# A change to a kernel

A Trainium2 kernel in raw Bass. Each change is traced through the code before it is run; then its result is given, and at the end why.

## The inputs

From the reference program:

~~~python
D_MODEL = 1024
BATCH = 1
SEQ = 256
DEPTH = 1
CONV_CH = D_MODEL
CONV_WIDTH = 31
N_HEADS = 16
HEAD_DIM = 64
ATTN_DIM = N_HEADS * HEAD_DIM
DILATION_GROUPS = ((128, 1), (512, 4), (2048, 16))
ATTN_BLOCK = 128
D_FF = 2816
FFN_CONV_WIDTH = 3
EPS = 1e-6
SPLITS = (2 * CONV_CH, 2 * CONV_CH + ATTN_DIM, 2 * CONV_CH + 2 * ATTN_DIM, 2 * CONV_CH + 3 * ATTN_DIM)
IN_COLS = 2 * CONV_CH + 3 * ATTN_DIM + 2 * D_MODEL
MLA_HEADS = 8
MLA_NOPE_DIM = 64
MLA_ROPE_DIM = 32
MLA_QK_DIM = MLA_NOPE_DIM + MLA_ROPE_DIM
MLA_V_DIM = 64
MLA_WIDTH = MLA_HEADS * MLA_V_DIM
MLA_Q_RANK = 384
MLA_KV_RANK = 256
ROPE_THETA = 10000.0
Q_BLOCK = 128
GLA_HEADS = 4
GLA_DV = D_MODEL // 2
GLA_DK = GLA_DV // 2
GLA_HEAD_K = GLA_DK // GLA_HEADS
GLA_HEAD_V = GLA_DV // GLA_HEADS
GLA_GATE_RANK = 16
GLA_GATE_TAU = 16.0
GLA_CHUNK = 64
D_FF_2 = -(-8 * D_MODEL // (3 * 256)) * 256
NORM_EPS = 1e-6
D_IN = sum(IN_SIZES)
_drawn_inputs = setup_inputs
def setup_inputs(seed=0):
    out = dict(first_inputs(seed))
    for name, value in second_inputs(seed + 1).items():
        if name != "x":
            out[name + "_2"] = value
    return out
def setup_inputs(seed=0):
    import zlib
    import numpy as np
    out = dict(_drawn_inputs(seed))
    spreads = {}
    factors = {'gate_b': 8.0,
     'conv_b': 2.963,
     'q_norm_g': 3.24,
     'k_norm_g': 2.852,
     'ffn_conv_b': 3.359,
     'ln_mix_2': 4.66,
     'mla_norm_cq_2': 8.0,
     'mla_norm_ckv_2': 8.0,
     'gla_b_gate_2': 5.179,
     'gla_norm_2': 8.0,
     'ln_ffn_2': 13.862,
     'final_norm_2': 8.072}
    for name, (base, spread) in spreads.items():
        noise = np.random.default_rng([zlib.crc32(name.encode()), seed]).standard_normal(out[name].shape)
        drawn = base * np.exp(spread * noise) if base else spread * noise
        out[name] = __import__('jax').numpy.asarray(drawn.astype(out[name].dtype))
    for name, factor in factors.items():
        out[name] = (out[name] * factor).astype(out[name].dtype)
    return out
~~~

## The kernel

This version passes the check below. Parts that the changes do not touch are left out, as marked.

~~~python
from contextlib import ExitStack
import numpy as np
import concourse.bass as bass
from concourse import mybir
F32 = mybir.dt.float32
F32R = mybir.dt.float32r
I32 = mybir.dt.int32
ALU = mybir.AluOpType
ACT = mybir.ActivationFunctionType
P = 128
S = 256
D = 1024
KD = D // P
FT = 22
NH = 16
MH = 8
# ... lines 17 to 21 left out
NB = 5
# ... lines 23 to 26 left out
TWO_PI = 2.0 * np.pi
# ... lines 28 to 30 left out
PI_F = 3.1415925
MAGIC = 12582912.0
LEVELS = (0, 32, 16, 8, 4, 2, 1)
def rng(a, n=P):
    return list(range(a, a + n))
def stream_jobs():
    jobs = []
    def add(key, name, cols, kt):
        jobs.append((key, name, cols, kt))
# ... lines 40 to 60 left out
    kr = 640
    for i in range(3):
        add(("cq", i), "w_in_2", rng(i * P), KD)
    for i in range(2):
        add(("ckv", i), "w_in_2", rng(384 + i * P), KD)
    add(("kr", 0), "w_in_2", rng(kr, 32) + rng(kr + 16, 16) + rng(kr, 16) + rng(1696, 16) * 4, KD)
    for i in range(2):
        add(("gq", i), "w_in_2", rng(672 + i * P), KD)
# ... lines 69 to 80 stand in the diff
    for i in range(4):
        add(("og", i), "w_in_2", rng(1712 + i * P), KD)
    for i in range(16):
        add(("g2", i), "w_in_2", rng(2224 + i * P), KD)
# ... lines 85 to 97 left out
    at, out = 0, []
    for key, name, cols, kt in stream_jobs():
        w = len(cols) // P
        at += -at % w
        out.append((key, name, cols, kt, at))
        at += kt * w
    return out, -(-at // CB)
# ... lines 105 to 111 stand in the diff
        out[n] = at
        at += w
    return out, at
BEHIND = (("uv", 1), ("ckv", 0), ("fu", 1))
def milestones():
    placed, _ = place_jobs()
    where, final = {}, {}
    for key, _, cols, kt, at in placed:
        w = len(cols) // P
        where[key] = (kt, at, w)
# ... lines 122 to 124 left out
    for key, (kt, at, w) in where.items():
# ... lines 126 to 138 left out
    beside = [{}, {}]
# ... lines 140 to 178 left out
            out[what][k] = total
            total += step(k, n)
    return out
def sq_slot(inst, i):
# ... lines 183 to 189 stand in the diff
    left, out = list(jobs), []
    for n in range(heads + 5):
        many = 1 + (len(left) > heads + 5 - n)
        out.append(left[:many])
        left = left[many:]
    return out
def two_blocks(nc, ws, x, vecs, pos, w_gate2, tabs, masks, out):
    V, NV = vec_at()
    _, n_chunks = place_jobs()
    WHERE, ENDS, USED, BLOCKS = milestones()
# ... lines 200 to 204 left out
        kt, at, w = WHERE[key]
# ... lines 206 to 208 left out
    with ExitStack() as st:
        def sem(name):
            return st.enter_context(nc.semaphore(name))
        def sb(c, name, shape, dt=F32):
            return c.enter_context(nc.sbuf_tensor(name, shape, dt))
# ... lines 214 to 219 left out
        vc = sb(st, "vc", [P, NV])
        hb = sb(st, "hb", [P, 16])
        cw5 = sb(st, "cw5", [P, 31 * 8])
        qg8 = sb(st, "qg8", [P, 1])
        cg5 = sb(st, "cg5", [P, 8])
# ... lines 225 to 231 stand in the diff
        sq = sb(st, "sq", [P, NSQ, S])
        sqa = sb(st, "sqa", [P, 2, S])
        with ExitStack() as c:
# ... lines 235 to 250 left out
        with ExitStack() as c:
            fx = sb(c, "fx", [P, FT, 2, S], F32R)
            ug = sb(c, "ug", [P, NB, S])
# ... lines 254 to 266 stand in the diff
            gq = sb(c, "gq", [P, 2, S])
            gk = sb(c, "gk", [P, 2, S])
            og = sb(c, "og", [P, 4, S])
            glr = sb(c, "glr", [P, S])
# ... lines 271 to 275 left out
            kd = sb(c, "kd", [P, 2, S])
            gs = sb(c, "gs", [P, 3, 2, P])
            ebl = sb(c, "ebl", [P, 2, 4])
# ... lines 279 to 286 stand in the diff
        sT2 = eb[:, :, :].rearrange("p a s -> p (a s)")[:, 0:768].rearrange("p (a s) -> p a s", a=2)
        sP2 = att[:, :, :].rearrange("p a s -> p (a s)")[:, 0:1152].rearrange("p (a s) -> p a s", a=3)
        gx, ge = eb[:, 0, :], eb[:, 1, :]
# ... lines 290 to 298 left out
        def vec(name, i=0):
            return vc[:, V[name] + i:V[name] + i + 1]
# ... lines 301 to 303 left out
        CX = pairs(cx, 5)
        MX = CX + pairs(mh3, 3)
        s_x = [sem("s_x0"), sem("s_x1")]
        s_vc, s_wg2, s_caus, s_msk, s_pos, s_out = (sem(n) for n in (
            "s_vc", "s_wg2", "s_caus", "s_msk", "s_pos", "s_out"))
        s_raw = [sem(f"s_raw{i}") for i in range(NRAW)]
        s_tb = [sem(f"s_tb{i}") for i in range(3)]
        s_hi, s_lov, s_log, s_mm = sem("s_hi"), sem("s_lov"), sem("s_log"), sem("s_mm")
        s_bank = [sem(f"s_bank{i}") for i in range(8)]
        s_con, s_cst = sem("s_con"), sem("s_cst")
        s_sq, s_add, s_sum, s_rms, s_nt, s_nhi, s_nlv, s_nlg = (sem(n) for n in (
            "s_sq", "s_add", "s_sum", "s_rms", "s_nt", "s_nhi", "s_nlv", "s_nlg"))
        s_xgh, s_xgl = sem("s_xgh"), sem("s_xgl")
        s_tapv, s_prod, s_tapg = sem("s_tapv"), sem("s_prod"), sem("s_tapg")
        s_hsq, s_hsum, s_hr, s_hsc = sem("s_hsq"), sem("s_hsum"), sem("s_hr"), sem("s_hsc")
        s_sc, s_max, s_exp, s_rec, s_nrm, s_tr, s_pv, s_ohi = (
            [sem(f"{n}{a}") for a in range(2)] for n in ("s_sc", "s_max", "s_exp", "s_rec", "s_nrm", "s_tr", "s_pv", "s_ohi"))
        s_ca, s_ctanh, s_cg, s_chi, s_clo = (sem(n) for n in ("s_ca", "s_ctanh", "s_cg", "s_chi", "s_clo"))
        s_mix, s_mixh, s_mixl = ([sem(f"{n}{a}") for a in range(2)] for n in ("s_mix", "s_mixh", "s_mixl"))
# ... lines 323 to 330 stand in the diff
            "s_gsq", "s_gsm", "s_gr", "s_ogt", "s_gn", "s_gg", "s_gph", "s_gpv", "s_gpg"))
        s_ov, s_og, s_oa = sem("s_ov"), sem("s_og"), sem("s_oa")
        FROM = norm_counts()
# ... lines 334 to 340 left out
        for s_, plan in ((s_tapv, TAPS_V), (s_tapg, TAPS_G)):
# ... lines 342 to 350 left out
        BANK, px_of = {}, {}
# ... lines 352 to 369 left out
        def _(e):
            uses, turn, seen = [0] * 8, {}, [-1]
            JOBS, SMALL, VALUES, LINEAR = (0, 1, 2, 3), (4, 5, 6), (7,), (4, 5, 6, 7)
            def take(key, ring):
                n = turn[ring] = turn.get(ring, -1) + 1
                b = ring[n % len(ring)]
                if uses[b]:
                    e.wait_ge(s_bank[b], uses[b])
                uses[b] += 1
                BANK[key] = (s_bank[b], uses[b])
                px_of[key] = px[b]
                return px[b]
            def job(key, xs, ready=None):
                kt, at_, w = WHERE[key]
                banks = [take((key, t), JOBS) for t in range(1 if w == 1 else 2)]
                for k in range(kt):
                    if ready:
                        ready(k)
                    c, o = (at_ + k * w) // CB, (at_ + k * w) % CB * P
                    if c != seen[0]:
                        seen[0] = c
                        e.wait_ge(*LOW[c])
                    H, L = whi[:, c % NSL, o:o + w * P], wlo[:, c % NSL, o:o + w * P]
                    xh, xl = xs[k]
                    first, end = k == 0, k == kt - 1
                    if w == 1:
                        b = banks[0]
                        e.matmul(b[:, 0:S], H, xh, start=first, stop=False)
                        e.matmul(b[:, 0:S], H, xl, start=False, stop=False)
                        m = e.matmul(b[:, 0:S], L, xh, start=False, stop=end)
                    else:
                        for t in range(2):
                            b, ts = banks[t], slice(t * P, t * P + P)
                            e.matmul(b[:, :], xh[:, ts], H, start=first, stop=False)
                            e.matmul(b[:, :], xh[:, ts], L, start=False, stop=False)
                            m = e.matmul(b[:, :], xl[:, ts], H, start=False, stop=end)
                    if (key, k) in BLOCKS:
                        m.then_inc(s_mm, 1)
            def sums(inst, ring=SMALL):
# ... lines 409 to 417 left out
                e.matmul(b[:, 0:S], ones[:, :], sq[:, sq_slot(inst, n - 1), :], start=False, stop=True,
                         skip_group_check=True).then_inc(s_sum, 1)
            def normed(inst):
                def ready(k):
# ... lines 422 to 426 left out
            def scores(a, h, parts):
                b = take(("sc", a, h), SMALL)
                n = 2 * len(parts)
                i = 0
                for q_, k_ in parts:
                    for o_, x_, y_ in ((b[:, 0:S], q_[:, P:S], k_[:, 0:S]), (b[:, S:S + P], q_[:, 0:P], k_[:, 0:P])):
                        i += 1
                        m = e.matmul(o_, x_, y_, start=(i == 1), stop=(i >= n - 1), skip_group_check=True)
                m.then_inc(s_sc[a], 1)
            def turn_probs(a, h, sP_):
                j = h % 3
                b = take(("tr", a, h), SMALL)
                e.wait_ge(s_nrm[a], h + 1)
                e.wait_ge(s_con, 6)
                e.transpose(b[:, 0:P], sP_[:, j, S:384], ident[:, :])
# ... lines 442 to 447 stand in the diff
                    pair[0] = take(("pv", a, h // 2), VALUES)
                b = pair[0]
                e.wait_ge(*BANK["tr", a, h])
                e.matmul(b[o:o + 64, 0:S], vt[:, 0, 64 * h:64 * h + 64], sT_[:, j, 0:S], start=True, stop=False,
                         skip_group_check=True)
                e.matmul(b[o:o + 64, P:S], vt[:, 1, 64 * h:64 * h + 64], sT_[:, j, S:384], start=False, stop=True,
                         skip_group_check=True).then_inc(s_pv[a], 1)
# ... lines 455 to 486 left out
            def heads_out(k):
                e.wait_ge(*BANK["pv", 0, k])
# ... lines 489 to 501 left out
            def gained(inst):
                def ready(k):
# ... lines 504 to 537 left out
            e.matmul(b[:, S:2 * S], wg2[64:80, P:2 * P], glr[64:80, :], start=False, stop=True,
                     skip_group_check=True).then_inc(s_dl, 1)
# ... lines 540 to 581 left out
            def linear_out():
# ... lines 583 to 586 left out
                for par in range(2):
# ... lines 588 to 594 left out
                    for p_ in range(2):
                        for ci in range(1, 4):
                            m = e.matmul(b[:, p_ * S + ci * 64:p_ * S + ci * 64 + 64], gs[o:o + 64, ci - 1, p_, :],
                                         qL[o:o + 64, p_, ci * 64:ci * 64 + 64], start=False, stop=True,
                                         skip_group_check=True)
                    m.then_inc(s_go, 1)
            def linear_sums():
                for pr in range(2):
                    b = take(("gs", pr), LINEAR)
                    e.wait_ge(s_gsq, 2 * pr + 2)
                    for n in range(2):
                        m = e.matmul(b[:, n * S:n * S + S], ones[:, :], sq[:, 2 * pr + n, :], start=(n == 0), stop=True,
                                     skip_group_check=True)
                    m.then_inc(s_gsm, 1)
            def linear(key):
                n = GLA_AFTER.get(key)
                if n is not None and n < 7:
                    products(n)
                elif n == 7:
                    turn_keys()
                elif n == 8:
                    chunk_sums()
                elif n == 10:
                    linear_out()
                elif n == 12:
# ... lines 620 to 632 stand in the diff
                linear(("kn", i))
            job(("mv", 0), CX[3:5])
            linear(("mv", 0))
            for i in range(4):
                job(("og", i), HX)
                linear(("og", i))
            def late(key):
                if key == ("go", 0):
                    e.wait_ge(s_gpv, 2)
                    e.wait_ge(s_gpg, 2)
                job(key, CX[0:4] if key[0] == "go" else HX)
                linear(key)
            for n in range(7):
# ... lines 646 to 666 stand in the diff
                e.wait_ge(*BANK["pv", 1, k])
            for i in range(KD):
                job(("mo", i), AX2, heads2_out if i == 0 else None)
            def mixed2(k):
# ... lines 671 to 677 left out
        def _(e):
            made = [0]
            def highs(c):
                while made[0] <= min(c, n_chunks - 1):
# ... lines 682 to 684 left out
                    if n >= NSL:
                        e.wait_ge(s_mm, USED[n - NSL])
                    e.activation(whi[:, n % NSL, :], raw[:, n % NRAW, :], ACT.Copy).then_inc(s_hi, 1)
            def beside(key):
                for c in range(first_chunk(key), last_chunk(key) + 1):
                    highs(ahead(c) + 1)
            def square(inst, i, tile):
                n, half, _ = NORMS[inst]
                to = sqa[:, half, :] if i == 0 else sq[:, sq_slot(inst, i), :]
                if i > NSQ:
                    e.wait_ge(s_add, FROM["add"][inst] + i - NSQ)
                e.activation(to, tile, ACT.Square).then_inc(s_sq, 1)
            def rms(inst, n):
                R = rst[:, NORMS[inst][2], 0:S]
                e.wait_ge(s_sum, FROM["sum"][inst] + 1)
                e.activation(R, px_of["sum", inst][:, 0:S], ACT.Ln, bias=vec("eps"), scale=1.0 / n).then_inc(
                    BANK["sum", inst][0], 1)
                e.wait_ge(*BANK["sum", inst])
                e.activation(R, R, ACT.Exp, scale=-0.5).then_inc(s_rms, 1)
            def high_tiles(inst, n, to, behind=None):
                for i in range(n):
                    e.wait_ge(s_nt, FROM["nt"][inst] + i + 1)
                    if behind:
                        e.wait_ge(s_mm, BLOCKS[behind, i])
                    e.activation(to[:, i, 0, :], sq[:, nt_slot(inst, i), :], ACT.Copy).then_inc(s_nhi, 1)
            def copy_out(key, dst, scale=1.0):
                beside(key)
                e.wait_ge(s_mm, ENDS[key])
                e.activation(dst, px_of[key, 0][:, 0:S], ACT.Copy, scale=scale).then_inc(BANK[key, 0][0], 1)
            def copy_rows(key, dst):
                e.wait_ge(s_mm, ENDS[key])
                for t in range(2):
                    e.activation(dst[t], px_of[key, t][:, :], ACT.Copy).then_inc(BANK[key, t][0], 1)
# ... lines 718 to 813 left out
            def values_high(a, h, to):
                if h % 2:
                    e.wait_ge(s_pv[a], h + 1)
                    e.activation(to[:, h // 2, 0, :], px_of["pv", a, h // 2][:, 0:S], ACT.Copy).then_inc(s_ohi[a], 1)
# ... lines 818 to 828 left out
            def conv_high(i):
                e.wait_ge(s_cg, i + 1)
                e.wait_ge(s_mm, ENDS["g", 15])
                e.activation(hx[:, i, 0, :], CA[:, i, :], ACT.Copy, scale=vec("conv_norm_g", i)).then_inc(s_chi, 1)
# ... lines 833 to 853 left out
            def split_high(a, i, G, to, after):
                e.wait_ge(s_mix[a], i + 1)
                e.wait_ge(s_mm, after)
                e.activation(to, G[:, i, :], ACT.Copy).then_inc(s_mixh[a], 1)
# ... lines 858 to 860 left out
            def residual(key, i, inst, g, free):
# ... lines 862 to 865 left out
                if g:
                    e.wait_ge(s_mm, free)
                    e.activation(hx[:, i, 0, :], X[:, i, :], ACT.Copy, scale=vec(g, i)).then_inc(s_xgh, 1)
                square(inst, i, X[:, i, :])
            for i in range(KD):
                residual(("wo", i), i, "n2", "norm2_g", ENDS["co", 7])
            def rotary():
# ... lines 873 to 880 stand in the diff
                keys = [(k, i) for i in range(FT) for k in (kg, ku)]
                def row(n):
                    i, j = n // 2, n // 2 % NB
                    buf, r = (ug[:, j, :], FT + i) if n % 2 == 0 else (uv[:, j, :], i)
                    if n % 2 == 0 and i >= NB:
                        e.wait_ge(s_mul[f], i - NB + 1)
                    elif n % 2 and i >= NB:
                        e.wait_ge(s_gat[f], i - NB + 1)
                    if f == 0:
# ... lines 890 to 892 left out
                        else:
                            e.wait_ge(s_mm, ENDS[keys[n]])
                            b = px_of[keys[n], 0]
                        e.activation(buf, b[:, 0:S], ACT.Identity, scale=vec("ffn_conv_w", 88 + r),
                                     bias=vec("ffn_conv_b", r)).then_inc(s_t1, 1)
                    elif n >= 4:
                        e.wait_ge(s_mm, ENDS[keys[n]])
                        e.activation(buf, px_of[keys[n], 0][:, 0:S], ACT.Copy).then_inc(BANK[keys[n], 0][0], 1)
                def tanh(i):
# ... lines 902 to 904 left out
                    e.activation(tt[:, i % NB, :], ug[:, i % NB, :], ACT.Tanh, scale=0.5).then_inc(s_tanh[f], 1)
                def high(i):
                    e.wait_ge(s_gat[f], i + 1)
                    e.activation(fx[:, i, 0, :], tt[:, i % NB, :], ACT.Copy).then_inc(s_fhi[f], 1)
# ... lines 909 to 937 left out
            e.wait_ge(s_mm, ENDS["dn", 7])
            e.wait_ge(s_sin, 1)
            e.dma_start(wg2[64:80, :], w_gate2).then_inc(s_wg2, 16)
            e.dma_start(caus[:, :], tabs[NH]).then_inc(s_caus, 16)
# ... lines 942 to 960 left out
            e.wait_ge(s_mm, ENDS["kr", 0])
            e.activation(glr[64:80, :], px_of[("kr", 0), 0][64:80, 0:S], ACT.Copy).then_inc(s_glr, 1)
            rms("cq", 3 * P)
            high_tiles("cq", 3, cx[:, 0:3, :, :])
            copy_out(("gq", 0), gq[:, 0, :], 0.125)
# ... lines 966 to 972 stand in the diff
            high_tiles("ckv", 2, cx[:, 3:5, :, :])
            e.wait_ge(s_da, 1)
            e.activation(ge, ge, ACT.Exp, scale=-1.0).then_inc(s_da, 1)
            e.wait_ge(s_da, 2)
            e.activation(ge, ge, ACT.Ln, bias=vec("one")).then_inc(s_da, 1)
# ... lines 978 to 996 left out
            def linear(key):
                n = GLA_AFTER.get(key)
                if n is None:
                    return
                if n < 6:
                    factors(n + 1)
                elif n == 6:
# ... lines 1004 to 1010 stand in the diff
                    for par in range(2):
                        e.wait_ge(s_go, par + 1)
                        e.activation(go[:, par, :], px_of["lo", par][:, 0:S], ACT.Copy)
                        e.activation(go[:, 2 + par, :], px_of["lo", par][:, S:2 * S], ACT.Copy).then_inc(
                            BANK["lo", par][0], 1)
                elif n == 11:
                    for h in range(4):
                        e.wait_ge(*BANK["lo", h % 2])
                        e.activation(sq[:, h, :], go[:, h, :], ACT.Square).then_inc(s_gsq, 1)
                elif n == 12:
                    e.preload_act_table_set(LOG)
                    for pr in range(2):
                        R = rst[:, pr, :]
                        e.wait_ge(s_gsm, pr + 1)
                        e.activation(R, px_of["gs", pr][:, :], ACT.Ln, bias=vec("eps"), scale=1.0 / P).then_inc(
                            BANK["gs", pr][0], 1)
                        e.wait_ge(*BANK["gs", pr])
                        e.activation(R, R, ACT.Exp, scale=-0.5).then_inc(s_gr, 1)
                elif n == 15:
                    e.wait_ge(s_mm, ENDS["mv", 0])
                    for h in range(4):
# ... lines 1032 to 1049 stand in the diff
                e.wait_ge(s_mm, ENDS["og", i])
                e.activation(og[:, i, :], px_of[("og", i), 0][:, 0:S], ACT.Tanh, scale=0.5).then_inc(s_ogt, 1)
                linear(("og", i))
            def late(key):
                beside(key)
                if key[0] == "g2":
                    n = key[1]
                    G = GA2 if n < 8 else GB2
                    e.wait_ge(s_mm, ENDS[key])
                    e.activation(G[:, n % 8, :], px_of[key, 0][:, 0:S], ACT.Tanh, scale=0.5).then_inc(BANK[key, 0][0], 1)
# ... lines 1060 to 1081 left out
            for n, i in enumerate((2, 5)):
                e.wait_ge(s_og, n + 1)
                e.activation(X[:, i, :], X[:, i, :], ACT.Copy, scale=vec("final_norm_2", i)).then_inc(s_oa, 1)
        @block.vector
        def _(e):
            made = [0]
            def lows(c):
                while made[0] <= c:
# ... lines 1090 to 1094 left out
                    if n >= NSL:
                        e.wait_ge(s_mm, USED[n - NSL])
                    e.tensor_tensor(wlo[:, n % NSL, :], raw[:, n % NRAW, :], whi[:, n % NSL, :], ALU.subtract).then_inc(
                        s_lov, 1)
            def beside(key):
                for c in range(first_chunk(key), last_chunk(key) + 1):
                    lows(ahead(c))
# ... lines 1102 to 1130 left out
            e.tensor_scalar(cw5[:, :], vc[:, V["conv_w"]:V["conv_w"] + 248], 0.5, None, ALU.mult).then_inc(s_cst, 1)
# ... lines 1132 to 1190 left out
                e.tensor_tensor(to[:, i, 1, :], px_of["pv", a, i][:, 0:S], to[:, i, 0, :], ALU.subtract).then_inc(
                    BANK["pv", a, i][0], 1)
# ... lines 1193 to 1211 left out
            for i in range(KD):
# ... lines 1213 to 1219 left out
                e.wait_ge(s_mm, ENDS["ao", i])
# ... lines 1221 to 1227 left out
            def mix(a, key, i, GA_, GB_, other):
                e.wait_ge(s_mm, ENDS[key])
# ... lines 1230 to 1243 left out
            def residual(key, i, inst, g, free):
# ... lines 1245 to 1247 left out
                e.wait_ge(s_mm, ENDS[key])
# ... lines 1249 to 1252 left out
            def low_gained(i, inst, g, free):
                e.wait_ge(s_xgh, FROM["xgh"][inst] + i + 1)
                e.wait_ge(s_mm, free)
# ... lines 1256 to 1259 left out
            def rotary(n):
                ang, kf, r0, r1 = (ug[:, k, :] for k in range(4))
                if n:
                    e.wait_ge(s_rot, n)
                if n == 0:
                    e.wait_ge(s_pos, 16)
                    e.tensor_copy(r0, posi).then_inc(s_rot, 1)
                elif n == 1:
                    e.tensor_scalar(ang, r0, vec("inv"), None, ALU.mult).then_inc(s_rot, 1)
                elif n == 2:
                    e.tensor_scalar(kf, ang, 1.0 / TWO_PI, MAGIC, ALU.mult, ALU.add).then_inc(s_rot, 1)
                elif n == 3:
                    e.tensor_scalar(kf, kf, MAGIC, None, ALU.subtract).then_inc(s_rot, 1)
                elif n < 7:
# ... lines 1274 to 1293 stand in the diff
                R = rst[:, NORMS[inst][2], 0:S]
                def row(n):
                    i, j = n // 2, n // 2 % NB
                    buf, r = (ug[:, j, :], FT + i) if n % 2 == 0 else (uv[:, j, :], i)
                    b = px_of[keys[n], 0]
                    done = BANK[keys[n], 0][0]
                    if n < 4:
                        z = buf if f else tt[:, i + 2 * (n % 2), :]
                        e.wait_ge(s_mm, ENDS[keys[n]])
# ... lines 1303 to 1310 left out
                    e.scalar_tensor_tensor(out=buf[:, 1:S], in0=b[:, 0:S - 1], scalar=vec("ffn_conv_w", 44 + r),
                                           in1=buf[:, 1:S], op0=ALU.mult, op1=ALU.add).then_inc(s_t2, 1)
                    e.wait_ge(s_t2, n + 1)
                    e.scalar_tensor_tensor(out=buf[:, 2:S], in0=b[:, 0:S - 2], scalar=vec("ffn_conv_w", r),
                                           in1=buf[:, 2:S], op0=ALU.mult, op1=ALU.add).then_inc(done, 1)
                def gated(i):
                    j = i % NB
                    e.wait_ge(s_mul[f], i + 1)
# ... lines 1319 to 1333 left out
                for i in range(KD):
                    e.wait_ge(s_mm, BLOCKS[keys[3], i])
# ... lines 1336 to 1356 left out
            def latent(n, key):
                e.wait_ge(s_mm, ENDS[key])
                e.tensor_tensor(cc[:, n, :], px_of[key, 0][:, 0:S], rst[:, 0, 0:S], ALU.mult).then_inc(BANK[key, 0][0], 1)
# ... lines 1360 to 1369 left out
            for i in range(KD):
                e.wait_ge(s_mm, BLOCKS[("ckv", 0), i])
# ... lines 1372 to 1376 left out
            beside(("ckv", 1))
            beside(("kr", 0))
            e.wait_ge(s_mm, ENDS["kr", 0])
# ... lines 1380 to 1387 stand in the diff
            for i in range(2):
                m = e.tensor_scalar(gx[:, i * S:i * S + S], px_of["dl"][:, i * S:i * S + S], vec("gla_b_gate_2", i), None,
                                    ALU.add)
# ... lines 1391 to 1394 left out
            e.wait_ge(s_da, 3)
            e.scalar_tensor_tensor(out=gx, in0=gx, scalar=0.0, in1=ge, op0=ALU.min, op1=ALU.subtract).then_inc(s_ds, 1)
            e.wait_ge(s_ds, 1)
            e.wait_ge(s_con, 9)
            e.tensor_tensor_scan(bcf, cm, gx, 0.0, ALU.mult, ALU.add).then_inc(s_ds, 1)
            beside(("gk", 1))
            beside(("gv", 0))
            def factors(n):
                s = LEVELS[n]
                bv = bcf.rearrange("p (n w) -> p n w", w=2 * s)
                if n == 1:
                    e.wait_ge(s_ds, 2)
                if n > 2:
                    e.wait_ge(s_kl, n - 2)
                e.tensor_tensor(eb[:, n % 2, :].rearrange("p (n w) -> p n w", w=2 * s), bv,
                                bv[:, :, s - 1:s].to_broadcast([P, 512 // (2 * s), 2 * s]), ALU.subtract).then_inc(s_fs, 1)
# ... lines 1411 to 1417 left out
            def level_add(n):
# ... lines 1419 to 1422 left out
                for par in range(2):
                    bt = px_of["pr", n, par][:, :].rearrange("p (a i) -> p a i", a=4)
                    to = at if n == 0 else tmp
                    if n == 1:
                        e.wait_ge(s_ds, 2)
                    elif n > 1:
                        e.wait_ge(s_la, 2 * (n - 2) + par + 1)
                    e.tensor_tensor(to[:, par, :].rearrange("p (a i) -> p a i", a=4), bt, mb, ALU.mult).then_inc(
                        BANK["pr", n, par][0], 1)
            def linear(key):
# ... lines 1433 to 1437 left out
                elif n == 6:
                    e.wait_ge(s_kl, 5)
                    e.tensor_tensor(eb[:, 1, :].rearrange("p (n w) -> p n w", w=64), bv64,
                                    last64.to_broadcast([P, 8, 64]), ALU.subtract).then_inc(s_fs, 1)
# ... lines 1442 to 1469 left out
                elif n in (13, 14):
                    pr = n - 13
                    e.wait_ge(s_gr, pr + 1)
                    for k in range(2):
                        h = 2 * pr + k
                        e.scalar_tensor_tensor(out=go[:, h, :], in0=go[:, h, :], scalar=vec("gla_norm_2"),
                                               in1=rst[:, pr, k * S:k * S + S], op0=ALU.mult, op1=ALU.mult).then_inc(s_gn, 1)
                elif n == 15:
                    for h in (0, 2):
                        e.wait_ge(s_gph, h + 1)
# ... lines 1480 to 1498 stand in the diff
            beside(("mv", 0))
            linear(("mv", 0))
            for i in range(4):
                beside(("og", i))
                e.wait_ge(s_ogt, i + 1)
                e.scalar_tensor_tensor(out=og[:, i, :], in0=og[:, i, :], scalar=1.0, in1=px_of[("og", i), 0][:, 0:S],
                                       op0=ALU.add, op1=ALU.mult).then_inc(BANK[("og", i), 0][0], 1)
                linear(("og", i))
            def late(key):
# ... lines 1508 to 1510 left out
                else:
                    i = key[1]
                    e.wait_ge(s_mm, ENDS[key])
# ... lines 1514 to 1542 left out
        def _(e):
            made = [0]
            def lows(c):
                while made[0] <= c:
# ... lines 1547 to 1551 left out
                    if n >= NSL:
                        e.wait_ge(s_mm, USED[n - NSL])
                    e.tensor_tensor(wlo[:, n % NSL, :], raw[:, n % NRAW, :], whi[:, n % NSL, :], ALU.subtract).then_inc(
                        s_log, 1)
            def beside(key):
                for c in range(first_chunk(key), last_chunk(key) + 1):
                    lows(ahead(c))
# ... lines 1559 to 1630 left out
            def split_low(a, i, G, to, hi, after):
                e.wait_ge(s_mixh[a], i + 1)
                e.tensor_tensor(to, G[:, i, :], hi, ALU.subtract).then_inc(s_mixl[a], 1)
            for i in range(KD):
# ... lines 1635 to 1640 stand in the diff
                    j = i % NB
                    e.wait_ge(*row_done(f, 2 * i))
                    e.wait_ge(*row_done(f, 2 * i + 1))
                    e.tensor_tensor(uv[:, j, :], uv[:, j, :], ug[:, j, :], ALU.mult).then_inc(s_mul[f], 1)
# ... lines 1645 to 1648 left out
                product(0)
                product(1)
                low(0)
                for i in range(2, FT - 1):
# ... lines 1653 to 1663 stand in the diff
            low_tiles("mix", hx, ("ckv", 0))
            add_square("cq", 1)
            low_tiles("cq", cx[:, 0:3, :, :])
            low_tiles("ckv", cx[:, 3:5, :, :])
# ... lines 1668 to 1675 left out
            def level_sum(n):
                for par in range(2):
                    e.wait_ge(*BANK["pr", n, par])
                    if n == 1:
                        e.wait_ge(*BANK["pr", 0, par])
                    else:
                        e.wait_ge(s_la, 2 * (n - 2) + par + 1)
                    e.tensor_tensor(at[:, par, :], at[:, par, :], tmp[:, par, :], ALU.add).then_inc(s_la, 1)
# ... lines 1684 to 1689 left out
            for h in range(4):
                e.wait_ge(s_gn, h + 1)
                e.wait_ge(*BANK[("og", h), 0])
                e.tensor_tensor(go[:, h, :], go[:, h, :], og[:, h, :], ALU.mult).then_inc(s_gg, 1)
# ... lines 1694 to 1705 left out
        def _(e):
# ... lines 1707 to 1715 left out
            def table(h):
                if h >= 3:
                    e.wait_ge(*BANK["sc", 0, h - 3])
                e.dma_start(tb[:, h % 3, :], tabs[h]).then_inc(s_tb[h % 3], 16)
# ... lines 1720 to 1738 left out
def shape_constants():
    p = np.arange(P)[:, None]
    d = P + p - np.arange(S)[None, :]
    count = ((d >= 0) & (d <= 128)).astype(np.float64) + ((d >= 0) & (d % 4 == 0)) + ((d >= 0) & (d % 16 == 0))
    lc = np.where(count > 0, np.log(np.maximum(count, 1)), NEG)
    tabs = np.empty((NH + 1, P, S), np.float32)
    for h in range(NH):
        slope = 2.0 ** (-8.0 * (h + 1) / NH)
        tabs[h] = np.where(count > 0, lc - slope * d, NEG)
    tabs[NH] = np.where(d >= 0, 0.0, NEG)
    j, i = np.arange(P)[:, None], np.arange(P)[None, :]
    ms = np.zeros((P, 7, P), np.float32)
    for n, s in enumerate(LEVELS):
        if s == 0:
            ms[:, n] = j == i
        else:
            ms[:, n] = (j // (2 * s) == i // (2 * s)) & (j % (2 * s) < s) & (i % (2 * s) >= s)
# ... lines 1756 to 1762 stand in the diff
    a = {k: np.ascontiguousarray(v) for k, v in inputs.items()}
    placed, n_chunks = place_jobs()
    ws = np.zeros((n_chunks, P, CW), np.float32)
    for _, name, cols, kt, at in placed:
        w = a[name][0]
        n = len(cols)
        for k in range(kt):
# ... lines 1770 to 1776 stand in the diff
        vecs[:, V[name]:V[name] + rows.shape[0]] = rows.T
    for name in ("norm1_g", "gate_b", "conv_b", "conv_norm_g", "norm2_g", "ffn_conv_b", "ln_mix_2", "mla_norm_cq_2",
                 "mla_norm_ckv_2", "gla_b_gate_2", "gla_norm_2", "ln_ffn_2", "final_norm_2", "conv_w", "ffn_conv_w"):
        put(name, a[name].reshape(-1, P))
    put("qg", np.concatenate([a["q_norm_g"][0]] * 2)[None])
# ... lines 1782 to 1787 stand in the diff
    xs = np.ascontiguousarray(a["x"][0].T.reshape(KD, P, S).transpose(1, 0, 2).reshape(P, KD * S))
    feed = {
        "ws": ws, "xs": xs, "vecs": vecs,
        "pos": np.ascontiguousarray(np.broadcast_to(a["positions_2"].reshape(1, S), (P, S))),
        "wgate": a["gla_w_gate2_2"][0], "tabs": tabs, "lmask": ms,
# ... lines 1793 to 1800 left out
~~~

## The check

Each version is built for the chip and then run in the instruction-level simulator with its race detector on. The run must end, and the outputs must be finite and agree with the reference within bounds. A version can fail by a data race, a semaphore race, a deadlock, NaN or inf, wrong values, a read of memory that it has not written, or a refusal by the build. The simulator fills memory that was never written with NaN and refuses most reads of bytes that still belong to an earlier tile. The race detector takes semaphore waits and drains, with what follows from them, as order. Queue order serves between TensorE's matmuls and transposes, except in the row-tile case below; on another engine it does not order a compute instruction's write after an earlier compute instruction's read, whatever the distance. It also counts as data races, when nothing orders them, two engines on one PSUM bank and 32-partition quadrant, reads included; two matmuls from different row tiles of one tiling mode into one bank and quadrant; and two Pool instructions in which different Q7 cores both read or both write the same 16 partitions, the cores being counted from each operand's start partition. A wait on an engine's compute instruction covers its earlier compute instructions. Most reads of SBUF or PSUM bytes last written under another tensor's name are refused, padding included.

## Change 1, to the kernel above

~~~diff
--- before.py
+++ after.py
@@ -69,12 +69,9 @@
     for i in range(2):
         add(("gk", i), "w_in_2", rng(928 + i * P), KD)
     add(("gv", 0), "w_in_2", rng(1184, 512), KD)
-    for i in range(4):
-        add(("qn", i), "mla_w_uq_2", rng(192 * i, 64) + rng(192 * i + 96, 64), 3)
-    for i in range(2):
-        add(("qr", i), "mla_w_uq_2", sum((rng(96 * (4 * i + h) + 64, 32) for h in range(4)), []), 3)
-        add(("qrs", i), "mla_w_uq_2",
-            sum((rng(96 * (4 * i + h) + 80, 16) + rng(96 * (4 * i + h) + 64, 16) for h in range(4)), []), 3)
+    for h in range(MH):
+        plain, turned = rng(96 * h, 64), rng(96 * h + 64, 32) + rng(96 * h + 80, 16) + rng(96 * h + 64, 16)
+        add(("qh", h), "mla_w_uq_2", turned + plain if h % 2 else plain + turned, 3)
     for i in range(4):
         add(("kn", i), "mla_w_ukv_2", rng(256 * i, 64) + rng(256 * i + 128, 64), 2)
     add(("mv", 0), "mla_w_ukv_2", sum((rng(128 * h + 64, 64) for h in range(MH)), []), 2)
@@ -105,7 +102,7 @@
 VECS = [("norm1_g", 8), ("gate_b", 16), ("conv_b", 8), ("conv_norm_g", 8), ("qg", 1), ("kg", 1),
         ("norm2_g", 8), ("ffn_conv_b", 44), ("ln_mix_2", 8), ("mla_norm_cq_2", 3), ("mla_norm_ckv_2", 2),
         ("gla_b_gate_2", 2), ("gla_norm_2", 1), ("ln_ffn_2", 8), ("final_norm_2", 8),
-        ("conv_w", 31 * 8), ("ffn_conv_w", 3 * 44), ("inv", 1), ("sgn", 1), ("eps", 1), ("one", 1), ("sel", P)]
+        ("conv_w", 31 * 8), ("ffn_conv_w", 3 * 44), ("inv", 1), ("sgn", 1), ("over", 1), ("shift", 1), ("eps", 1), ("one", 1), ("sel", P)]
 def vec_at():
     at, out = 0, {}
     for n, w in VECS:
@@ -183,7 +180,7 @@
     return SQ_AT.get(inst, 0) + (0 if inst == "ckv" else (i - 1) % NSQ)
 def nt_slot(inst, i):
     return (NT_AT.get(inst, 0) + i) % NSQ
-GLA_AFTER = {("qn", 2): 1, ("qrs", 0): 2, ("kn", 1): 3, ("mv", 0): 4, ("og", 0): 5, ("og", 1): 6, ("og", 2): 7,
+GLA_AFTER = {("qh", 2): 1, ("qh", 5): 2, ("kn", 1): 3, ("mv", 0): 4, ("og", 0): 5, ("og", 1): 6, ("og", 2): 7,
              ("og", 3): 8, ("g2", 0): 9, ("g2", 1): 10, ("g2", 2): 11, ("g2", 3): 12, ("g2", 4): 13, ("g2", 5): 14,
              ("g2", 6): 15}
 def attention_fills(heads, jobs):
@@ -225,7 +222,7 @@
         ones = sb(st, "ones", [P, P])
         bd = sb(st, "bd", [P, P])
         ident = sb(st, "ident", [P, P])
-        rope = sb(st, "rope", [P, 4, S])
+        rope = sb(st, "rope", [P, 3, S])
         wg2 = sb(st, "wg2", [80, S])
         caus = sb(st, "caus", [P, S])
         rst = sb(st, "rst", [P, 2, 512])
@@ -254,13 +251,10 @@
             uv = sb(c, "uv", [P, NB, S])
             tt = sb(c, "tt", [P, NB, S])
         with ExitStack() as c:
-            qn = sb(c, "qn", [P, 4, S])
-            qr = sb(c, "qr", [P, 2, S])
-            kn = sb(c, "kn", [P, 4, S])
-            krp = sb(c, "krp", [P, S])
+            KH = sb(c, "KH", [P, 4, 2, S])
             cc = sb(c, "cc", [P, 5, S])
             cx = sb(c, "cx", [P, 5, 2, S], F32R)
-            mv = sb(c, "mv", [P, 2, 512])
+            mv = sb(c, "mv", [P, 2, 4, 3, 64])
             gv = sb(c, "gv", [P, 2, 512])
             GA2 = sb(c, "GA2", [P, KD, S])
             GB2 = sb(c, "GB2", [P, KD, S])
@@ -279,8 +273,11 @@
             go = sb(c, "go", [P, 4, S])
             msk = sb(c, "msk", [P, 7, P])
             mx2 = sb(c, "mx2", [P, MH, 8])
-            mh3 = sb(c, "mh3", [P, 3, 2, S], F32R)
             ax2 = sb(c, "ax2", [P, 4, 2, S], F32R)
+            with ExitStack() as h:
+                QH = sb(h, "QH", [P, MH, S])
+            with ExitStack() as h:
+                mh3 = sb(h, "mh3", [P, 3, 2, S], F32R)
         at, tmp = att[:, 0:2, :], att[:, 2:4, :]
         cm = tmp[:, 0, :]
         sS2 = cc[:, :, :].rearrange("p a s -> p (a s)")[:, 0:1152].rearrange("p (a s) -> p a s", a=3)
@@ -323,8 +320,9 @@
         s_t1, s_t2, s_row = sem("s_t1"), sem("s_t2"), sem("s_row")
         s_tanh, s_mul, s_gat, s_fhi, s_flg, s_flv = (
             [sem(f"{n}{a}") for a in range(2)] for n in ("s_tanh", "s_mul", "s_gat", "s_fhi", "s_flg", "s_flv"))
-        s_rot, s_sin, s_rp, s_glr, s_rk, s_dl, s_da, s_ds = (sem(n) for n in (
-            "s_rot", "s_sin", "s_rp", "s_glr", "s_rk", "s_dl", "s_da", "s_ds"))
+        s_rot, s_sin, s_glr, s_rk, s_dl, s_da, s_ds = (sem(n) for n in (
+            "s_rot", "s_sin", "s_glr", "s_rk", "s_dl", "s_da", "s_ds"))
+        s_pad, s_kh = sem("s_pad"), sem("s_kh")
         s_fs, s_fa, s_fe, s_kl, s_ql, s_pr, s_la, s_dec, s_dk, s_tk, s_cu, s_go = (sem(n) for n in (
             "s_fs", "s_fa", "s_fe", "s_kl", "s_ql", "s_pr", "s_la", "s_dec", "s_dk", "s_tk", "s_cu", "s_go"))
         s_gsq, s_gsm, s_gr, s_ogt, s_gn, s_gg, s_gph, s_gpv, s_gpg = (sem(n) for n in (
@@ -442,6 +440,16 @@
                 e.transpose(b[:, P:S], sP_[:, j, 0:P], ident[:, :])
                 e.transpose(b[:, S:384], sP_[:, j, P:S], ident[:, :]).then_inc(s_tr[a], 1)
             pair = {}
+            def values_full(a, h, vt, sT_):
+                j, par = h % 2, h % 2
+                if par == 0:
+                    pair[0] = take(("pv", a, h // 2), VALUES)
+                b = pair[0]
+                e.wait_ge(*BANK["tr", a, h])
+                v0, v1 = (vt[:, t, h // 2, par:par + 2, :].rearrange("p e w -> p (e w)") for t in range(2))
+                e.matmul(b[:, 0:S], v0, sT_[:, j, 0:S], start=(par == 0), stop=False, skip_group_check=True)
+                e.matmul(b[:, P:S], v1, sT_[:, j, S:384], start=False, stop=(par == 1),
+                         skip_group_check=True).then_inc(s_pv[a], 1)
             def values(a, h, vt, sT_):
                 j, o = h % 2, 64 * (h % 2)
                 if h % 2 == 0:
@@ -620,13 +628,9 @@
                     linear_sums()
             products(0)
             ready = normed("cq")
-            for i in range(4):
-                job(("qn", i), CX[0:3], ready if i == 0 else None)
-                linear(("qn", i))
-            for i in range(2):
-                job(("qr", i), CX[0:3])
-                job(("qrs", i), CX[0:3])
-                linear(("qrs", i))
+            for h in range(MH):
+                job(("qh", h), CX[0:3], ready if h == 0 else None)
+                linear(("qh", h))
             ready = normed("ckv")
             for i in range(4):
                 job(("kn", i), CX[3:5], ready if i == 0 else None)
@@ -646,21 +650,19 @@
                 late(("g2", n))
             for n in range(MH + 5):
                 if n < MH:
-                    o, j, o2, j2 = 64 * (n % 2), n // 2, 32 * (n % 4), n // 4
-                    e.wait_ge(*BANK[("qn", j), 0])
-                    e.wait_ge(*BANK[("kn", j), 0])
-                    e.wait_ge(s_rp, j2 + 1)
+                    e.wait_ge(*BANK[("qh", n), 0])
+                    e.wait_ge(*BANK[("kn", n // 2), 0])
                     if n == 0:
                         e.wait_ge(*BANK["rk"])
+                        e.wait_ge(s_pad, 3)
                         for t in range(2):
                             e.wait_ge(*BANK[("mv", 0), t])
-                    scores(1, n, [(qn[o:o + 64, j, :], kn[o:o + 64, j, :]),
-                                  (qr[o2:o2 + 32, j2, :], krp[o2:o2 + 32, :])])
+                    scores(1, n, [(QH[:, n, :], KH[:, n // 2, n % 2, :])])
                 for group in FILL2[n]:
                     for key in group:
                         late(key)
                 if 0 <= n - 5 < MH:
-                    values(1, n - 5, mv, sT2)
+                    values_full(1, n - 5, mv, sT2)
                 if 0 <= n - 4 < MH:
                     turn_probs(1, n - 4, sP2)
             def heads2_out(k):
@@ -873,8 +875,7 @@
                 e.wait_ge(s_mul[0], FT)
                 e.dma_start(posi, pos).then_inc(s_pos, 16)
             def sines():
-                e.wait_ge(s_rot, 11)
-                e.activation(rope[:, 1, :], ug[:, 2, :], ACT.Sin)
+                e.wait_ge(s_rot, 10)
                 e.activation(rope[:, 0, :], ug[:, 3, :], ACT.Sin).then_inc(s_sin, 1)
             def ffn(f):
                 kg, ku, kdn, inst, g, before, after, g_after = FFNS[f]
@@ -966,7 +967,9 @@
             e.wait_ge(*BANK["dl"])
             e.activation(ge, gx, ACT.Abs).then_inc(s_da, 1)
             e.wait_ge(s_rk, 1)
-            e.activation(krp[:, :], px_of["rk"][:, 0:S], ACT.Copy).then_inc(BANK["rk"][0], 1)
+            turned = px_of["rk"][:, 0:S].rearrange("p (a s) -> p a s", a=1)
+            e.activation(KH[64:P, :, 0, :], turned[64:P].to_broadcast([64, 4, S]), ACT.Copy)
+            e.activation(KH[0:64, :, 1, :], turned[0:64].to_broadcast([64, 4, S]), ACT.Copy).then_inc(BANK["rk"][0], 1)
             copy_out(("gq", 1), gq[:, 1, :], 0.125)
             e.preload_act_table_set("natural_log")
             rms("ckv", 2 * P)
@@ -1004,7 +1007,6 @@
                     decays()
                 elif n == 7:
                     e.wait_ge(s_tk, 1)
-                    e.wait_ge(s_rp, 2)
                     e.activation(kd[:, :, :].rearrange("p a s -> p (a s)"), px_of["tk"][:, :], ACT.Copy).then_inc(
                         BANK["tk"][0], 1)
                 elif n == 10:
@@ -1032,18 +1034,20 @@
                         e.wait_ge(s_gg, h + 1)
                         e.activation(cx[:, h, 0, :], go[:, h, :], ACT.Copy).then_inc(s_gph, 1)
             factors(1)
+            for h in range(MH):
+                beside(("qh", h))
+                linear(("qh", h))
             for i in range(4):
-                copy_out(("qn", i), qn[:, i, :], 96.0 ** -0.5)
-                linear(("qn", i))
-            for i in range(2):
-                beside(("qr", i))
-                beside(("qrs", i))
-                linear(("qrs", i))
-            for i in range(4):
-                copy_out(("kn", i), kn[:, i, :])
+                beside(("kn", i))
+                e.wait_ge(s_mm, ENDS["kn", i])
+                e.activation(KH[0:64, i, 0, :], px_of[("kn", i), 0][0:64, 0:S], ACT.Copy)
+                e.activation(KH[64:P, i, 1, :], px_of[("kn", i), 0][64:P, 0:S], ACT.Copy).then_inc(BANK[("kn", i), 0][0], 1)
                 linear(("kn", i))
             beside(("mv", 0))
-            copy_rows(("mv", 0), [mv[:, t, :] for t in range(2)])
+            e.wait_ge(s_mm, ENDS["mv", 0])
+            for t in range(2):
+                e.activation(mv[:, t, :, 0:3:2, :], px_of[("mv", 0), t][:, :].rearrange("p (a e w) -> p a e w", a=4, e=2),
+                             ACT.Copy).then_inc(BANK[("mv", 0), t][0], 1)
             linear(("mv", 0))
             for i in range(4):
                 beside(("og", i))
@@ -1274,20 +1278,19 @@
                     e.scalar_tensor_tensor(out=ang, in0=kf, scalar=-(C1, C2, C3)[n - 4], in1=ang, op0=ALU.mult,
                                            op1=ALU.add).then_inc(s_rot, 1)
                 elif n == 7:
-                    e.tensor_scalar(r0, ang, PI_F, -PI_F, ALU.min, ALU.max).then_inc(s_rot, 1)
+                    e.tensor_scalar(kf, ang, vec("over"), -TWO_PI, ALU.is_gt, ALU.mult).then_inc(s_rot, 1)
                 elif n == 8:
-                    e.tensor_scalar(kf, ang, float(np.pi / 2), -TWO_PI, ALU.is_gt, ALU.mult).then_inc(s_rot, 1)
+                    e.scalar_tensor_tensor(out=r1, in0=kf, scalar=vec("shift"), in1=ang, op0=ALU.add,
+                                           op1=ALU.add).then_inc(s_rot, 1)
                 elif n == 9:
-                    e.scalar_tensor_tensor(out=r1, in0=kf, scalar=float(np.pi / 2), in1=ang, op0=ALU.add,
-                                           op1=ALU.add).then_inc(s_rot, 1)
-                elif n == 10:
                     e.tensor_scalar(r1, r1, PI_F, -PI_F, ALU.min, ALU.max).then_inc(s_rot, 1)
                 else:
                     e.wait_ge(s_sin, 1)
-                    e.tensor_scalar(rope[:, 1, :], rope[:, 1, :], vec("sgn"), None, ALU.mult).then_inc(s_rot, 1)
-                    e.wait_ge(s_rot, 12)
-                    e.tensor_scalar(rope[:, 2:4, :], rope[:, 0:2, :], 96.0 ** -0.5, None, ALU.mult).then_inc(s_rot, 1)
-            ROTARY = {0: (0, 1), 1: (2, 3, 4), 2: (5, 6, 7), 3: (8, 9, 10), 4: (11,)}
+                    e.tensor_scalar(rope[:, 0, :], rope[:, 0, :], vec("sgn"), None, ALU.mult).then_inc(s_rot, 1)
+                    e.wait_ge(s_rot, 11)
+                    e.tensor_scalar(rope[64:P, 1, :], rope[64:P, 0, :], 96.0 ** -0.5, None, ALU.mult).then_inc(s_rot, 1)
+                    e.tensor_scalar(rope[0:64, 2, :], rope[0:64, 0, :], 96.0 ** -0.5, None, ALU.mult).then_inc(s_rot, 1)
+            ROTARY = {0: (0, 1), 1: (2, 3, 4), 2: (5, 6), 3: (7, 8, 9), 4: (10,)}
             def ffn(f):
                 kg, ku, kdn, inst, g, before, after, g_after = FFNS[f]
                 keys = [(k, i) for i in range(FT) for k in (kg, ku)]
@@ -1380,8 +1383,7 @@
             e.wait_ge(s_glr, 1)
             e.wait_ge(s_rot, 13)
             b = px_of[("kr", 0), 0]
-            e.tensor_tensor(glr[0:32, :], b[0:32, 0:S], rope[0:32, 0, :], ALU.mult)
-            e.tensor_tensor(glr[32:64, :], b[32:64, 0:S], rope[32:64, 1, :], ALU.mult).then_inc(BANK[("kr", 0), 0][0], 1)
+            e.tensor_tensor(glr[0:64, :], b[0:64, 0:S], rope[0:64, 0, :], ALU.mult).then_inc(BANK[("kr", 0), 0][0], 1)
             norm("cq", cc[:, 0:3, :], "mla_norm_cq_2", cx[:, 0:3, :, :])
             beside(("gq", 0))
             e.wait_ge(s_dl, 1)
@@ -1480,19 +1482,14 @@
                         e.tensor_tensor(cx[:, h, 1, :], go[:, h, :], cx[:, h, 0, :], ALU.subtract).then_inc(s_gpv, 1)
             factors(1)
             scaled_queries(1)
-            for i in range(4):
-                beside(("qn", i))
-                linear(("qn", i))
-            for i in range(2):
-                for key, to, tab, s_ in ((("qr", i), qr, 2, 0), (("qrs", i), kd, 3, 0)):
-                    beside(key)
-                    e.wait_ge(s_mm, ENDS[key])
-                    e.tensor_tensor(to[:, i, :], px_of[key, 0][:, 0:S], rope[:, tab, :], ALU.mult).then_inc(
-                        BANK[key, 0][0], 1)
-                e.wait_ge(*BANK[("qr", i), 0])
-                e.wait_ge(*BANK[("qrs", i), 0])
-                e.tensor_tensor(qr[:, i, :], qr[:, i, :], kd[:, i, :], ALU.add).then_inc(s_rp, 1)
-                linear(("qrs", i))
+            for h in range(MH):
+                beside(("qh", h))
+                e.wait_ge(s_mm, ENDS["qh", h])
+                if h == 0:
+                    e.wait_ge(s_pad, 2)
+                e.tensor_tensor(QH[:, h, :], px_of[("qh", h), 0][:, 0:S], rope[:, 1 + h % 2, :], ALU.mult).then_inc(
+                    BANK[("qh", h), 0][0], 1)
+                linear(("qh", h))
             for i in range(4):
                 beside(("kn", i))
                 linear(("kn", i))
@@ -1635,6 +1632,11 @@
                 split_low(0, i, GA, ax[:, i, 1, :], ax[:, i, 0, :], ENDS["ao", 7])
             for i in range(KD):
                 add_square("n2", i)
+            def plain_rows():
+                e.wait_ge(s_mm, ENDS["wo", 7])
+                e.memset(rope[0:64, 1, :], 96.0 ** -0.5).then_inc(s_pad, 1)
+                e.memset(rope[64:P, 2, :], 96.0 ** -0.5).then_inc(s_pad, 1)
+                e.wait_ge(s_pad, 2)
             def ffn(f):
                 kg, ku, kdn, inst, _, _, after, _ = FFNS[f]
                 def product(i):
@@ -1653,11 +1655,14 @@
                     low(i - 1)
                     product(i)
                 product(FT - 1)
+                if f == 0:
+                    plain_rows()
                 for i in range(KD):
                     add_square(after, i)
             ffn(0)
             e.wait_ge(s_mm, ENDS["dn", 7])
             e.wait_ge(s_sin, 1)
+            e.memset(mv[:, :, :, 1, :], 0.0).then_inc(s_pad, 1)
             e.memset(cm, 1.0).then_inc(s_con, 1)
             e.wait_ge(s_con, 8)
             e.memset(cm.rearrange("p (a b) -> p a b", b=64)[:, :, 0:1], 0.0).then_inc(s_con, 1)
@@ -1756,7 +1761,10 @@
     half = np.arange(16, dtype=np.float32) / np.float32(16)
     inv = (np.float32(1.0) / (np.float32(10000.0) ** half)).astype(np.float32)
     q = np.arange(P)
-    return tabs, ms.reshape(P, 7 * P), inv[q % 16], np.where(q % 32 < 16, -1.0, 1.0).astype(np.float32)
+    cosine = q % 64 < 32
+    sgn = np.where(~cosine & (q % 32 < 16), -1.0, 1.0).astype(np.float32)
+    over, shift = (np.where(cosine, np.pi / 2, v).astype(np.float32) for v in (100.0, 0.0))
+    return tabs, ms.reshape(P, 7 * P), inv[q % 16], sgn, over, shift
 def kernel(**inputs):
     import concourse.bacc as bacc
     from concourse.bass_utils import run_bass_kernel_spmd
@@ -1770,7 +1778,7 @@
             b = at + k * (n // P)
             o = b % CB * P
             ws[b // CB, :, o:o + n] = w[k * P:(k + 1) * P][:, cols]
-    tabs, ms, inv, sgn = shape_constants()
+    tabs, ms, inv, sgn, over, shift = shape_constants()
     V, NV = vec_at()
     vecs = np.zeros((P, NV), np.float32)
     def put(name, rows):
@@ -1782,6 +1790,8 @@
     put("kg", np.concatenate([a["k_norm_g"][0]] * 2)[None])
     put("inv", inv[None])
     put("sgn", sgn[None])
+    put("over", over[None])
+    put("shift", shift[None])
     put("eps", np.full((1, P), EPS, np.float32))
     put("one", np.ones((1, P), np.float32))
     put("sel", np.tile(np.eye(32, dtype=np.float32), (4, 4)))
~~~

### Trace

1. The diff, hunk by hunk.
- `stream_jobs`: the eight `qn`/`qr`/`qrs` jobs become eight `("qh", h)` jobs, 128 columns, kt 3.
- `VECS` gains `over` and `shift`.
- `GLA_AFTER` keys move to `("qh", 2)` and `("qh", 5)`.
- `rope` shrinks to 3 planes.
- `qn`, `qr`, `kn`, `krp` give way to `KH`; `mv` becomes `[P, 2, 4, 3, 64]`.
- `QH` and `mh3` get successive inner scopes after `ax2`.
- `s_rp` goes; `s_pad` and `s_kh` arrive.
- TensorE: `values_full`, the `qh` jobs, one-part `scores`, a wait `s_pad, 3`.
- ScalarE: one Sin, broadcast copies into `KH`, the `s_rp` wait dropped, split `kn` copies, strided `mv` copy.
- VectorE: rotary renumbered, one `glr[0:64]` product, `QH` products.
- Pool: `plain_rows`, the `mv` memset.
- Host: `sgn`, `over`, `shift`.

2. `s_rot` by hand. Steps n = 0..9 add one each: 10. `sines` waits `s_rot, 10`, after the clamp of `r1` = `ug[:, 3, :]`, which it reads. Step 10 waits `s_sin, 1`, applies `sgn` (11), waits 11, writes `rope[64:P, 1]` (12) and `rope[0:64, 2]` (13). The unchanged `e.wait_ge(s_rot, 13)` matches, and it precedes the `QH` products on VectorE.

3. Table values. Rows with `q % 64 < 32` have `over` = `shift` = π/2 and give the cosine. Other rows have `over` = 100, so `kf` = 0 and `r1` = `ang`, clamped, a sine. `sgn` is −1 on rows 32–47 and 96–111. The `kr` job's rows 0–31 are the key and rows 32–63 the half-swapped key, so `rope[0:64, 0]` reproduces both old products.

4. Scores. Head 0: columns `plain + turned`, table `rope[:, 1]`: rows 0–63 the memset `96 ** -0.5`, rows 64–95 scaled cosine, rows 96–127 scaled signed sine. `KH[:, 0, 0]` holds head 0's keys on rows 0–63 and `rk` rows 64–127. `sel` tiles `eye(32)`, and the old code read `krp` at all four 32-row offsets, so each block holds the rotated key. The contraction sums the plain part, the cosine part and the sine part. Head 7: `turned + plain`, `rope[:, 2]`, `KH[:, 3, 1]` with `rk` on rows 0–63 and head 7's keys on rows 64–127. The layouts agree.

5. `scores` with one part: n = 2. The first matmul has `start`, the second writes columns 256–383. The Trainium skill, PSUM — Partial Sum Buffer, states that a starting matmul clears the bits of the whole bank on its quadrants and later ones overwrite where bits are clear; the columns are disjoint, so both are right.

6. `values_full`, h = 0 then 1. `mv[..., 0:2, :]` flattens to head 0's values and zeros; `mv[..., 1:3, :]` to zeros and head 1's values. h = 0 starts columns 0–255 and adds into 128–255; h = 1 adds everywhere. Slot 1 is zeroed by the third `s_pad` increment, awaited at n == 0. Slots 0 and 2 are covered by `BANK[("mv", 0), t]`. Only one `start` falls in bank 7 per pair.

7. PSUM readers. The `rk` and `kn` banks are read by two ScalarE copies with the increment on the second, which covers the first. The `qh` banks are read by VectorE alone after `ENDS["qh", h]`. TensorE's `KH` and `QH` reads follow `BANK["rk"]`, `BANK[("kn", n // 2), 0]`, `BANK[("qh", n), 0]`.

8. `s_pad` has one producer, Pool, in queue order; waits at 2 and 3 are unambiguous. The two memsets of `plain_rows` touch partitions 0–63 and 64–127, disjoint even with cores counted from the start partition. Does the second clash with an earlier Pool instruction on partitions 64–127 under other core numbers? Before it stand `product(FT - 1)` and earlier products, writing `uv` on all 128 partitions from partition 0. The memset at 64:P assigns core 0 to partitions 64–79, where `product` used core 4. Both write. No wait on `s_mul[0]` stands between `product(FT - 1)` and `plain_rows`; the only wait, `ENDS["wo", 7]`, precedes the whole FFN. The bytes differ, `uv` against `rope`. The check's wording names partitions; a race is defined as two accesses to the same memory, so this is a possible finding, not a certain one. The `e.wait_ge(s_pad, 2)` closes the later side.

9. Removed wait `s_rp, 2`. It guarded `kd` against the old `qrs` use; `kd` now has only the `tk` copy as writer in the printed lines.

10. `QH` and `mh3` share bytes: both scopes open at the same point. `QH` is 8×256×4 = 8192 bytes, `mh3` 6144. `mh3` is written through `MX`, whose writers are left out; `split_high` waits on a caller's `after`. The `mo` jobs come after all attention on TensorE, and the mix consumes them, so any `mh3` write after `s_mix[1]` follows the last `QH` read. No `QH` read follows.

11. The scope's size. Old: `qn` 4096, `qr` 2048, `kn` 4096, `krp` 1024, `mv` 4096 = 15360 ahead of `cc`. New: `KH` 8192 ahead of `cc`, `mv` 6144. `cc` and `cx` move down from 11264 to 8192; everything after `mv` moves down 1024. Total change: −1024 + 2048 (`QH` over `mh3`) − 1024 (`rope`) + 8 bytes. Growth is negligible.

12. Aliasing with the first FFN scope: `fx` is 22×2×1024 = 45056 bytes from the same base. `mv` sits at 8192 + 5120 + 10240 = 23552 to 29696, inside `fx`. Its memset follows `e.wait_ge(s_mm, ENDS["dn", 7])`, after TensorE's last `fx` read, which itself follows the `fx` writes. `KH`, `cc` writes depend on second-block matmuls, later still.

13. Aliasing with the second FFN, which writes `fx`, `ug`, `uv`, `tt` again over this scope: those writes depend on matmuls after `mo` and the mix. `QH` lands above byte 60416 or near it; its writes follow `ENDS["qh", h]`. `posi` and the tensors `GA`, `GB`, `CA`, `X` are defined in lines left out; a placement shift against them cannot be tested.

14. Operands. `is_gt` with one pointer scalar and one immediate, and `scalar_tensor_tensor` with all SBUF inputs at partition 0, are legal. `rope[64:P]` in and out start in one quadrant. The broadcast PSUM read keeps partitions in dim 0 and uses step 0 later. Pool's memsets target SBUF only.

15. Weighing. Counts, layouts and first writes close on printed lines. The riskiest new accesses are the `mv` memset over `fx`, closed by `ENDS["dn", 7]`, and the `rope[64:P, 2]` memset behind `product(FT - 1)`, which writes other bytes and is closed forward by `s_pad, 2`. A race there is possible, not shown. A pass is forecast.

Verdict before the run: it passes the check (chance of passing: 66 in 100).

### Result

The version failed with a data race.

~~~text
RaceCondition: Serialization hazard (Pool instruction with Q7 core 4 writing SBUF partitions 64-79 then Pool instruction with Q7 core 0 writing SBUF partitions 64-79): the earlier instruction is Pool instruction #212 and engine Pool is only synchronized with Pool instructions through #211 when the current instruction issues; two Q7 cores both reading, or both writing, the same 16 SBUF partitions at the same time can corrupt data and hang the Pool engine (seen on trn2 hardware). Make the Pool engine wait for the earlier instruction's completion before it issues the current one.
Earlier instruction:
I-12923 :  PL TensorTensor wait:S[s_bank3]>=30 out=[dt.float32@uv_set+256:[[1280, 128], [1, 256]]] in=[dt.float32@uv_set+256:[[1280, 128], [1, 256]], dt.float32@ug_set+256:[[1280, 128], [1, 256]]] op=AluOpType.mult  update:S[s_mul0]++1
Current instruction:
I-12926 :  PL Memset out=[dt.float32@rope_set+49664:[[768, 64], [1, 256]]] mode=Const constant=1037108716  update:S[s_pad]++1
~~~

## Trying a fix

Step 8 found it: Pool #212 is `product(FT - 1)`, core 4 on partitions 64-79; I-12926 is `e.memset(rope[64:P, 2, :], ...)`, core 0 there, with sync only through #211. The repair needs a Pool wait for `s_mul[0]` at `FT` before this memset.

~~~diff
--- before.py
+++ after.py
@@ -1635,4 +1635,5 @@
             def plain_rows():
                 e.wait_ge(s_mm, ENDS["wo", 7])
+                e.wait_ge(s_mul[0], FT)
                 e.memset(rope[0:64, 1, :], 96.0 ** -0.5).then_inc(s_pad, 1)
                 e.memset(rope[64:P, 2, :], 96.0 ** -0.5).then_inc(s_pad, 1)
~~~

`s_mul[0]` reaches `FT` when the last product completes, and a wait on it covers the earlier Pool instructions. The two memsets use disjoint partitions, and `s_pad` at 2 closes the later side. No count changes, and the products need nothing from `plain_rows`, so no deadlock arises. The remaining risk is a second fault the first one hid: the overlaid `QH` and `mh3`, the strided `mv`, or shifted placements in left-out lines. Chance of passing: 82 in 100.

The patched version passed the check.

The run confirms that `e.wait_ge(s_mul[0], FT)` cures the fault in the simulator; the patched version was not run on a chip. The wait also stands before `e.memset(rope[0:64, 1, :], ...)`, whose core numbers match the product's, so that memset gives up its overlap with the last product for no need. No hidden second fault appeared, and no other printed place needs mending.

## Why change 1 failed

The check states the rule: two Pool instructions in which different Q7 cores both write the same 16 partitions race when nothing orders them, whatever the bytes, the cores being counted from each operand's start partition. Before the change, `add_square` followed the last product, with no such memset.

The message reports corruption and hangs on trn2. The Trainium skill, GPSIMD Engine Reference, confirms that consecutive Pool instructions are no barrier between cores.

The trace in hindsight. Step 8 found the exact pair, the two core numbers and the missing wait, then withdrew: "The bytes differ, `uv` against `rope`." It took a data race to need common bytes, while the check counts the Pool case as a race by cores and partitions alone. The `s_mul[0]` increment of the last product was not awaited on Pool before the memsets, so the finding was certain.

Step 15 repeated the error: "writes other bytes and is closed forward by `s_pad, 2`". That wait orders only what comes after the memsets.

Step 11's "`cc` and `cx` move down from 11264 to 8192" holds for `cc`; `cx` moves from 16384 to 13312. Its "15360 ahead of `cc`" is also false: that sum includes the 4096 bytes of `mv`, which stands after `cx`, so 11264 bytes stood ahead of `cc`. Its "everything after `mv` moves down 1024" fails for `ax2` and `mh3`, which change places: within the scope, `ax2` moves down by 7168 bytes and `mh3` moves up by 7168. The total change it draws still holds.

To carry over. When a change adds or moves a Pool compute instruction, number the cores of it and of the Pool instructions before and after it from each operand's start partition. Where different cores both read or both write the same 16 partitions, a wait or an explicit drain on Pool must show the earlier instruction's completion before Pool issues the later one. Under this check, different tensors do not excuse the pair.
